# A change to a kernel

A Trainium2 kernel in Tile. Each change is traced through the code before it is run; then its result is given, and at the end why.

## The inputs

From the reference program:

~~~python
D_MODEL = 1024
BATCH = 1
SEQ = 1024
DEPTH = 2
N_EVEN = (DEPTH + 1) // 2
N_ODD = DEPTH // 2
QBLK = 128
EPS = 1e-6
MASK_VALUE = -1e30
A_WIDTH = D_MODEL // 2
A_HEAD_DIM = 64
A_HEADS = A_WIDTH // (2 * A_HEAD_DIM)
B_WIDTH = D_MODEL - A_WIDTH
POOL_WINDOWS = (2, 4, 8, 16)
B_GROUPS = len(POOL_WINDOWS)
B_GROUP_DIM = B_WIDTH // B_GROUPS
AB_IN = 3 * A_WIDTH + B_WIDTH
C_HEAD_DIM = 64
C_Q_HEADS = D_MODEL // C_HEAD_DIM
C_KV_HEADS = 2
C_GROUP = C_Q_HEADS // C_KV_HEADS
C_WINDOW = 128
C_IN = (C_Q_HEADS + 2 * C_KV_HEADS) * C_HEAD_DIM
D_FF = 2816
CONV_W = 3
kernel_name = "hybrid_diffattn_pool_swa_sink_convffn"
_drawn_inputs = setup_inputs
def setup_inputs(seed: int = 0) -> dict:
    key = jax.random.key(seed)
    ks = jax.random.split(key, 24)
    f32 = jnp.float32
    nrm = lambda k, shape, s: jax.random.normal(k, shape, f32) * s
    return {
        "x": nrm(ks[0], (BATCH, SEQ, D_MODEL), 1.0),
        "ab_norm": 1.0 + nrm(ks[1], (N_EVEN, D_MODEL), 0.02),
        "ab_w_in": nrm(ks[2], (N_EVEN, D_MODEL, AB_IN), D_MODEL ** -0.5),
        "a_q_norm": 1.0 + nrm(ks[3], (N_EVEN, A_HEAD_DIM), 0.02),
        "a_k_norm": 1.0 + nrm(ks[4], (N_EVEN, A_HEAD_DIM), 0.02),
        "a_lambda": nrm(ks[5], (N_EVEN, 4, A_HEAD_DIM), 0.1),
        "a_sub_norm": 1.0 + nrm(ks[6], (N_EVEN, 2 * A_HEAD_DIM), 0.02),
        "b_w_group": nrm(ks[7], (N_EVEN, B_GROUPS, B_GROUP_DIM, B_GROUP_DIM), B_GROUP_DIM ** -0.5),
        "b_scale": 1.0 + nrm(ks[8], (N_EVEN, B_WIDTH), 0.1),
        "ab_w_out": nrm(ks[9], (N_EVEN, A_WIDTH + B_WIDTH, D_MODEL), (A_WIDTH + B_WIDTH) ** -0.5),
        "c_norm": 1.0 + nrm(ks[10], (N_ODD, D_MODEL), 0.02),
        "c_w_in": nrm(ks[11], (N_ODD, D_MODEL, C_IN), D_MODEL ** -0.5),
        "c_q_norm": 1.0 + nrm(ks[12], (N_ODD, C_HEAD_DIM), 0.02),
        "c_k_norm": 1.0 + nrm(ks[13], (N_ODD, C_HEAD_DIM), 0.02),
        "c_sinks": nrm(ks[14], (N_ODD, C_Q_HEADS), 0.5),
        "c_w_out": nrm(ks[15], (N_ODD, C_Q_HEADS * C_HEAD_DIM, D_MODEL), (C_Q_HEADS * C_HEAD_DIM) ** -0.5),
        "f_norm": 1.0 + nrm(ks[16], (DEPTH, D_MODEL), 0.02),
        "f_w_up": nrm(ks[17], (DEPTH, D_MODEL, 2 * D_FF), D_MODEL ** -0.5),
        "f_conv": nrm(ks[18], (DEPTH, CONV_W, 2 * D_FF), CONV_W ** -0.5),
        "f_conv_b": nrm(ks[19], (DEPTH, 2 * D_FF), 0.02),
        "f_w_down": nrm(ks[20], (DEPTH, D_FF, D_MODEL), D_FF ** -0.5),
    }
def setup_inputs(seed=0):
    import zlib
    import numpy as np
    out = dict(_drawn_inputs(seed))
    spreads = {}
    factors = {'a_q_norm': 5.07,
     'a_k_norm': 6.421,
     'a_sub_norm': 5.006,
     'c_norm': 8.0,
     'c_q_norm': 8.0,
     'c_k_norm': 8.0,
     'f_norm': 3.395,
     'f_conv_b': 3.419,
     'c_sinks': 64.0}
    for name, (base, spread) in spreads.items():
        noise = np.random.default_rng([zlib.crc32(name.encode()), seed]).standard_normal(out[name].shape)
        drawn = base * np.exp(spread * noise) if base else spread * noise
        out[name] = __import__('jax').numpy.asarray(drawn.astype(out[name].dtype))
    for name, factor in factors.items():
        out[name] = (out[name] * factor).astype(out[name].dtype)
    return out
~~~

## The kernel

This version passes the check below. Parts that the changes do not touch are left out, as marked.

~~~python
import math
from contextlib import ExitStack
import numpy as np
import concourse.bacc as _bacc
import concourse.bass as bass
import concourse.tile as tile
from concourse import mybir
from concourse.bass_utils import run_bass_kernel_spmd as _run
from concourse._compat import with_exitstack
F32 = mybir.dt.float32
F32R = mybir.dt.float32r
I32 = mybir.dt.int32
AF = mybir.ActivationFunctionType
ALU = mybir.AluOpType
AX = mybir.AxisListType
P = 128
D = 1024
S = 1024
ND = D // P
NB = S // P
HALF = 512
NF = 22
EPS = 1e-6
BIG = 1e30
AH = 4
LAM_INIT = 0.8 - 0.6 * math.exp(-0.3 * 0)
WINDOWS = (2, 4, 8, 16)
NG = 4
PAR_NORM = 0
PAR_AQ, PAR_AK, PAR_SUB, PAR_CQ, PAR_CK = 32, 33, 34, 35, 36
PAR_BS = 37
PAR_SINK = 41
PAR_N = 57
class Trunk:
    def __init__(self, ctx, tc, I, out):
        self.tc, self.nc, self.I, self.out = tc, tc.nc, I, out
        mk = lambda name, bufs, **k: ctx.enter_context(tc.tile_pool(name=name, bufs=bufs, **k))
        self.pc = mk("const", 1)
        self.pa = mk("acts", 1)
        self.pw = mk("weights", 1)
        self.pt = mk("small", 4)
        self.ps = mk("psum", 1, space=bass.MemoryType.PSUM)
        self.pd = mk("spill", 1, space=bass.MemoryType.DRAM)
        self.n = 0
    BUFS = {"x": 8, "xg": 16, "g": 10, "t": 5, "wr": 2, "ws": 6}
    def big(self, tag, dt=F32, shape=(P, 1024)):
        self.n += 1
        return self.pa.tile(list(shape), dt, name=f"{tag}_{self.n}", tag=tag, bufs=self.BUFS[tag])
    def half(self, dt=F32, shape=(P, 512)):
        self.n += 1
        return self.pa.tile(list(shape), dt, name=f"hf_{self.n}", tag="hf", bufs=4)
    def small(self, cols, tag, dt=F32, bufs=2):
        self.n += 1
        return self.pt.tile([P, cols], dt, name=f"{tag}_{self.n}", tag=tag, bufs=bufs)
    BANKS = {"s": 3, "q": 3, "d": 2}
    def bank(self, tag="q"):
        self.n += 1
        return self.ps.tile([P, 512], F32, name=f"ps{tag}_{self.n}", tag="ps" + tag, bufs=self.BANKS[tag])
    def mm3(self, out, pairs):
        k = 0
        n = 3 * len(pairs)
        for (ah, al), (bh, bl) in pairs:
            for a, b in ((ah, bh), (ah, bl), (al, bh)):
                self.nc.tensor.matmul(out, a, b, start=(k == 0), stop=(k == n - 1))
                k += 1
    def urgent(self):
        return self.tc.high_priority(offset=4000)
    def split(self, raw, hi, lo, eng=None):
        nc = self.nc
        nc.scalar.activation(hi, raw, AF.Copy)
        (eng or nc.vector).tensor_tensor(out=lo, in0=raw, in1=hi.bitcast(F32), op=ALU.subtract)
# ... lines 72 to 80 left out
    @staticmethod
    def drain(gen):
        for _ in gen:
            pass
    def load_split(self, src, tag="ws", shape=(P, 1024)):
        nc = self.nc
        raw = self.big("wr", F32, shape)
        nc.sync.dma_start(raw[:], src)
        hi = self.big(tag, F32R, shape)
        lo = self.big(tag, F32R, shape)
        with self.urgent():
            self.split(raw[:], hi[:], lo[:], nc.gpsimd)
        return hi, lo
    def rsqrt(self, out, z, cols):
        nc = self.nc
        seed = self.small(cols, "seed", I32)
        nc.vector.tensor_scalar(seed[:], z.bitcast(I32), -0.5, float(0x5F3759DF), ALU.mult, ALU.add)
        zh = self.small(cols, "zh")
        nc.vector.tensor_scalar(zh[:], z, -0.5, None, ALU.mult)
        y = seed[:].bitcast(F32)
        for it in range(3):
            t = self.small(cols, "nt")
            nc.vector.tensor_tensor(out=t[:], in0=y, in1=y, op=ALU.mult)
            nc.vector.tensor_tensor(out=t[:], in0=t[:], in1=zh[:], op=ALU.mult)
            if it < 2:
                yn = self.small(cols, "ny")
                dst = yn[:]
            else:
                dst = out
            nc.vector.scalar_tensor_tensor(
                out=dst, in0=t[:], scalar=1.5, in1=y, op0=ALU.add, op1=ALU.mult)
            y = dst
    def setup(self):
        nc, I = self.nc, self.I
        c = lambda name, cols, dt=F32: self.pc.tile([P, cols], dt, name=name, tag=name)
        self.par = c("par", PAR_N)
        nc.sync.dma_start(self.par[:], I["params"])
        self.idn = c("idn", P)
        nc.sync.dma_start(self.idn[:], I["ident"])
        self.cnt = c("cnt", 16)
        nc.sync.dma_start(self.cnt[:], I["counts"])
        nc.vector.reciprocal(self.cnt[:], self.cnt[:])
        self.gq = c("gq", 2)
        nc.vector.tensor_scalar(self.gq[:, 0:1], self.par[:, PAR_AQ:PAR_AQ + 1], -0.125, None, ALU.mult)
        nc.vector.tensor_scalar(self.gq[:, 1:2], self.par[:, PAR_CQ:PAR_CQ + 1], -0.125, None, ALU.mult)
        self.subg = c("subg", 1)
        nc.vector.tensor_scalar(
            self.subg[:], self.par[:, PAR_SUB:PAR_SUB + 1], 1.0 - LAM_INIT, None, ALU.mult)
        self.nsink = c("nsink", 16)
        nc.vector.tensor_scalar(
            self.nsink[:], self.par[:, PAR_SINK:PAR_SINK + 16], -1.0, None, ALU.mult)
        lam = self.half()
        nc.sync.dma_start(lam[:, :256], I["lam"])
        lp = lam[:, :256].rearrange("p (a b d) -> p a b d", a=2, b=2)
        pv = lam[:, 256:384].rearrange("p (a d) -> p a d", a=2)
        nc.vector.tensor_tensor(out=pv, in0=lp[:, :, 0, :], in1=lp[:, :, 1, :], op=ALU.mult)
        ls = c("lamsum", 2)
        nc.vector.tensor_reduce(ls[:], pv, axis=AX.X, op=ALU.add)
        le = c("lamexp", 2)
        nc.scalar.activation(le[:], ls[:], AF.Exp)
        self.neglam = c("neglam", 1)
        nc.vector.scalar_tensor_tensor(
            out=self.neglam[:], in0=le[:, 1:2], scalar=LAM_INIT, in1=le[:, 0:1],
            op0=ALU.subtract, op1=ALU.subtract)
        self.conv = []
        for l in range(2):
            t = c(f"conv{l}", 2 * NF * 4)
            nc.sync.dma_start(t[:], I["conv"][l])
            self.conv.append(t)
    def norm_begin(self, idx):
        self.nidx = idx
        self.nxg = [(self.big("xg", F32R), self.big("xg", F32R)) for _ in range(ND)]
        self.nacc = [None, None]
        self.nr = self.small(NB, "r", bufs=2)
        self.nrbc = self.big("rbc")
    BUFS["rbc"] = 1
    def norm_feed(self, d, h, x):
        nc = self.nc
        sl = slice(h * HALF, (h + 1) * HALF)
        g = self.par[:, PAR_NORM + 8 * self.nidx + d:PAR_NORM + 8 * self.nidx + d + 1]
        hi, lo = self.nxg[d]
# ... lines 162 to 164 left out
        sq = self.half()
# ... lines 166 to 171 left out
    def norm_stats(self, h):
        nc = self.nc
        acc = self.nacc[h]
        pt = self.bank()
        for b in range(4):
            nc.tensor.transpose(pt[:, b * P:(b + 1) * P], acc[:, b * P:(b + 1) * P], self.idn[:])
        ms = self.small(4, "ms")
# ... lines 179 to 184 left out
        for b in range(4):
            nc.tensor.matmul(
                pb[:, b * P:(b + 1) * P],
                self.nr[:, 4 * h + b:4 * h + b + 1].to_broadcast([P, P]), self.idn[:],
                start=True, stop=True)
        nc.scalar.activation(self.nrbc[:, h * HALF:(h + 1) * HALF], pb[:], AF.Copy)
    def norm_done(self):
        return self.nxg, self.nr, self.nrbc
    def contract(self, ws, gs, x, after=None):
        nc = self.nc
        for h in range(2):
            for d in range(ND):
                yield 0.65 * len(ws)
                po = self.bank("dq"[d % 2])
                self.mm3(po[:], [((wh[:, d * P:(d + 1) * P], wl[:, d * P:(d + 1) * P]), g(h))
                                 for (wh, wl), g in zip(ws, gs)])
                xs = x[d][:, h * HALF:(h + 1) * HALF]
                with self.urgent():
                    nc.vector.tensor_tensor(out=xs, in0=po[:], in1=xs, op=ALU.add)
                if after is not None:
                    after(d, h, xs)
            if after is not None:
                after(None, h, None)
    def ffn(self, layer, x, norm, after):
        nc, I = self.nc, self.I
        xg, r, rbc = norm
        conv = self.conv[layer]
        def up_weights(i):
            return [self.load_split(I["w_up"][layer, 2 * i + k]) for k in range(2)]
        def convolve(ps, f):
            cw = lambda k: conv[:, 4 * f + k:4 * f + k + 1]
            hr = self.big("t")
            for h in range(2):
                sl = slice(h * HALF, (h + 1) * HALF)
                nc.vector.tensor_tensor(out=hr[:, sl], in0=ps[h][:], in1=rbc[:, sl], op=ALU.mult)
            c = self.big("t")
            nc.scalar.activation(c[:], hr[:], AF.Identity, bias=cw(3), scale=cw(2))
            nc.vector.scalar_tensor_tensor(
                out=c[:, 1:], in0=hr[:, :S - 1], scalar=cw(1), in1=c[:, 1:], op0=ALU.mult, op1=ALU.add)
            nc.vector.scalar_tensor_tensor(
                out=c[:, 2:], in0=hr[:, :S - 2], scalar=cw(0), in1=c[:, 2:], op0=ALU.mult, op1=ALU.add)
            return c
        def up(i, w):
            pss = [[None, None], [None, None]]
            order = [(0, 0), (1, 0), (0, 1), (1, 1)] if i == 0 else [(0, 0), (0, 1), (1, 0), (1, 1)]
            for k, h in order:
                wh, wl = w[k]
                sl = slice(h * HALF, (h + 1) * HALF)
                pss[k][h] = self.bank("s")
                self.mm3(pss[k][h][:], [((wh[:, d * P:(d + 1) * P], wl[:, d * P:(d + 1) * P]),
                                          (xg[d][0][:, sl], xg[d][1][:, sl])) for d in range(ND)])
            cg = convolve(pss[0], 2 * i)
            th = self.big("t")
            nc.scalar.activation(th[:], cg[:], AF.Tanh, scale=0.5)
            nc.vector.scalar_tensor_tensor(
                out=th[:], in0=th[:], scalar=1.0, in1=cg[:], op0=ALU.add, op1=ALU.mult)
            cu = convolve(pss[1], 2 * i + 1)
            nc.vector.scalar_tensor_tensor(
                out=cu[:], in0=th[:], scalar=0.5, in1=cu[:], op0=ALU.mult, op1=ALU.mult)
            gh, gl = self.big("g", F32R), self.big("g", F32R)
            self.split(cu[:], gh[:], gl[:])
            return gh, gl
        def acc(g):
            gh, gl = g
            return lambda h: (gh[:, h * HALF:(h + 1) * HALF], gl[:, h * HALF:(h + 1) * HALF])
        w = up_weights(0)
        pend = None
        gs = []
        for i in range(NF):
            wn = up_weights(i + 1) if i + 1 < NF else None
            gs.append(up(i, w))
            w = wn
            if pend is not None and i % 2 == 0:
                self.down(layer, pend, acc, x, None)
                pend = None
            if len(gs) == 2:
                pend = (i - 1, gs)
                gs = []
        self.down(layer, pend, acc, x, after)
    def down(self, layer, pend, acc, x, after):
        i0, gs = pend
        ws = [self.load_split(self.I["w_down"][layer, i0 + k], tag="g") for k in range(len(gs))]
        self.drain(self.contract(ws, [acc(g) for g in gs], x, after))
    def in_weights(self, src):
        return [self.load_split(src[k], shape=(P, 4, 256)) for k in range(2)]
    def in_tokens(self, w, xg, b):
        po = self.bank("d")
        out = po[:, 0:256]
        n = 0
        for d in range(ND):
            wh, wl = w[d // 4]
            xh, xl = (t[:, b * P:(b + 1) * P] for t in xg[d])
            for a, m in ((xh, wh), (xh, wl), (xl, wh)):
                self.nc.tensor.matmul(out, a, m[:, d % 4, :], start=(n == 0), stop=(n == 23))
                n += 1
        return out
    def head_stats(self, po, ncol, ms, raw):
        nc = self.nc
        with self.urgent():
            nc.scalar.activation(raw, po, AF.Copy)
            self.n += 1
            sq = self.pt.tile([P, 256], F32, name=f"sqq_{self.n}", tag="sqq", bufs=2)
            nc.scalar.activation(sq[:, :ncol], po, AF.Square)
            nc.vector.tensor_reduce(
                ms, sq[:, :ncol].rearrange("p (g e) -> p g e", e=64), axis=AX.X, op=ALU.add)
    def head_norm(self, ms, r, k, raws, blocks):
        nc = self.nc
        cols = NB * k
        msv = ms[:].rearrange("p (b k) -> p b k", k=k)
        rb = r[:, :, None].to_broadcast([P, NB, k])
        z = self.small(cols, "hz")
        zv = z[:].rearrange("p (b k) -> p b k", k=k)
        nc.vector.tensor_tensor(out=zv, in0=msv, in1=rb, op=ALU.mult)
        nc.vector.tensor_tensor(out=zv, in0=zv, in1=rb, op=ALU.mult)
        nc.vector.tensor_scalar(z[:], z[:], 1.0 / 64, EPS, ALU.mult, ALU.add)
        R = self.small(cols, "hr")
        self.rsqrt(R[:], z[:], cols)
        Rv = R[:].rearrange("p (b k) -> p b k", k=k)
        nc.vector.tensor_tensor(out=Rv, in0=Rv, in1=rb, op=ALU.mult)
        for i, raw in enumerate(raws):
            v = raw[:].rearrange("p (b k e) -> p b k e", b=blocks, k=k)
            nc.vector.tensor_tensor(
                out=v, in0=v,
                in1=Rv[:, i * blocks:(i + 1) * blocks, :, None].to_broadcast([P, blocks, k, 64]),
                op=ALU.mult)
    def stack_q(self, get, gain, dst0, dst1):
        nc = self.nc
        for h in range(2):
            pt = self.bank()
            for b in range(4):
                nc.tensor.transpose(pt[:, b * P:(b + 1) * P], get(4 * h + b), self.idn[:])
            sl = slice(h * HALF, (h + 1) * HALF)
            for m, dst in enumerate((dst0, dst1)):
                src = pt[m * 64:(m + 1) * 64, :]
                gm = gain[m * 64:(m + 1) * 64, :]
                nc.scalar.activation(dst[0:64, sl], src, AF.Copy, scale=gm)
                nc.vector.scalar_tensor_tensor(
                    out=dst[64:128, sl], in0=src, scalar=gm, in1=dst[0:64, sl].bitcast(F32),
                    op0=ALU.mult, op1=ALU.subtract)
    def stack_k(self, get, gain, dsts):
        nc = self.nc
        for h in range(2):
            pt = self.bank()
            for b in range(4):
                nc.tensor.transpose(pt[:, b * P:(b + 1) * P], get(4 * h + b), self.idn[:])
            sl = slice(h * HALF, (h + 1) * HALF)
            for m, (dh, dl) in enumerate(dsts):
                src = pt[m * 64:(m + 1) * 64, :]
                gm = gain[m * 64:(m + 1) * 64, :]
                for q in range(2):
                    rows = slice(q * 64, (q + 1) * 64)
                    nc.scalar.activation(dh[rows, sl], src, AF.Copy, scale=gm)
                    nc.vector.scalar_tensor_tensor(
                        out=dl[rows, sl], in0=src, scalar=gm, in1=dh[0:64, sl].bitcast(F32),
                        op0=ALU.mult, op1=ALU.subtract)
    def project_qk(self, w, norm, raws):
        xg, r, _ = norm
        raws += [self.big("x"), self.big("x")]
        ms = self.small(NB * 4, "hms", bufs=2)
        for b in range(NB):
            po = self.in_tokens(w, xg, b)
            self.head_stats(po, 256, ms[:, 4 * b:4 * b + 4],
                            raws[b // 4][:, (b % 4) * 256:(b % 4 + 1) * 256])
            if b == NB - 1:
                self.head_norm(ms, r, 4, raws, 4)
            yield 2.6
    def project_v(self, w, norm, raws):
        xg, r, _ = norm
        raws += [self.big("x"), self.big("x")]
        for b in range(NB):
            po = self.in_tokens(w, xg, b)
            with self.urgent():
                self.nc.scalar.activation(
                    raws[b // 4][:, (b % 4) * 256:(b % 4 + 1) * 256], po, AF.Copy, scale=r[:, b:b + 1])
            yield 2.6
    def split_v(self, raws):
        vs = []
        for i in range(4):
            v = self.big("g", F32R, (P, 2, 2, 2, P))
            src = raws[i // 2][:, (i % 2) * 512:(i % 2 + 1) * 512].rearrange("p (b h e) -> p b h e", b=2, h=2)
            for b in range(2):
                hi, lo = v[:, b, :, 0, :], v[:, b, :, 1, :]
                self.split(src[:, b], hi, lo)
            vs.append(v)
        return vs
    def a_attend(self, h, raws, vs, o):
        nc, I = self.nc, self.I
        tab = self.big("t")
        nc.sync.dma_start(tab[:], I["tab_a"][h])
        q = [self.big("g", F32R) for _ in range(2)]
        k = [(self.big("g", F32R), self.big("g", F32R)) for _ in range(2)]
        get = lambda o: (lambda b: raws[b // 4][:, (b % 4) * 256 + o:(b % 4) * 256 + o + P])
        self.stack_q(get(0), self.gq[:, 0:1], *q)
        self.stack_k(get(P), self.par[:, PAR_AK:PAR_AK + 1], k)
        yield 8.0
        ms = self.small(NB, "oms")
        r0 = self.small(NB, "r0")
        for j in range(NB):
            n = (j + 1) * P
            l = self.small(2, "l")
            ps = []
            for m in range(2):
                p = self.big("t")
                low = 3e38
                for c in range(0, n, HALF):
                    w = min(HALF, n - c)
                    e = max(w, 256)
                    s = self.bank("s")
                    for t, kk in enumerate(k[m]):
                        nc.tensor.matmul(s[:, :e], q[m][:, j * P:(j + 1) * P], kk[:, c:c + e],
                                         start=(t == 0), stop=(t == 1))
                    mn = self.small(1, "mn")
                    nc.vector.tensor_tensor_reduce(
                        out=p[:, c:c + w], in0=s[:, :w], in1=tab[:, S - n + c:S - n + c + w],
                        scale=1.0, scalar=low, op0=ALU.add, op1=ALU.min, accum_out=mn[:])
                    low = mn[:]
                nc.scalar.activation(p[:, :n], p[:, :n], AF.Exp, bias=mn[:], scale=-1.0,
                                     accum_out=l[:, m:m + 1])
                ps.append(p)
                yield 0.3 + 0.14 * (j + 1)
            rl = self.small(2, "rl")
            nc.vector.reciprocal(rl[:], l[:])
            nc.vector.tensor_copy(r0[:, j:j + 1], rl[:, 0:1])
# ... lines 408 to 415 left out
            for c in range(0, n, HALF):
# ... lines 417 to 421 left out
                th, tl = self.half(F32R), self.half(F32R)
                self.split(pt[:, :w], th[:, :w], tl[:, :w])
                for kb in range(w // P):
                    b = c // P + kb
                    v = vs[b // 2][:, b % 2, h % 2].rearrange("p t e -> p (t e)")
                    for t, tt in enumerate((th, tl)):
                        nc.tensor.matmul(po[:, :256], tt[:, kb * P:(kb + 1) * P], v,
                                         start=(b == 0 and t == 0), stop=(b == j and t == 1))
            ob = o[:, j * P:(j + 1) * P]
            nc.vector.tensor_reduce(
                ob, po[:, :256].rearrange("p (t e) -> p e t", t=2), axis=AX.X, op=ALU.add)
            self.n += 1
            sq = self.pt.tile([P, 256], F32, name=f"sqq_{self.n}", tag="sqq", bufs=2)
            nc.scalar.activation(sq[:, :P], ob, AF.Square, accum_out=ms[:, j:j + 1])
            yield 0.8 + 0.28 * (j + 1)
        z = self.small(NB, "oz")
        nc.vector.tensor_tensor(out=z[:], in0=ms[:], in1=r0[:], op=ALU.mult)
        nc.vector.tensor_tensor(out=z[:], in0=z[:], in1=r0[:], op=ALU.mult)
        nc.vector.tensor_scalar(z[:], z[:], 1.0 / P, EPS, ALU.mult, ALU.add)
        R = self.small(NB, "oR")
        self.rsqrt(R[:], z[:], NB)
        nc.vector.tensor_tensor(out=R[:], in0=R[:], in1=r0[:], op=ALU.mult)
        ov = o[:].rearrange("p (b e) -> p b e", b=NB)
        nc.vector.tensor_tensor(
            out=ov, in0=ov, in1=R[:, :, None].to_broadcast([P, NB, P]), op=ALU.mult)
# ... lines 447 to 451 left out
        yield 3.0
    def a_pool(self, g, w, wg, norm, dst):
        nc = self.nc
        xg, _, rbc = norm
        wh, wl = w
        u = self.big("x")
        for h in range(2):
            sl = slice(h * HALF, (h + 1) * HALF)
            pu = self.bank("s")
            self.mm3(pu[:], [((wh[:, d * P:(d + 1) * P], wl[:, d * P:(d + 1) * P]),
                              (xg[d][0][:, sl], xg[d][1][:, sl])) for d in range(ND)])
            nc.vector.tensor_tensor(out=u[:, sl], in0=pu[:], in1=rbc[:, sl], op=ALU.mult)
        win = WINDOWS[g]
        s, step = u, 1
        while step < win:
            t = self.big("t")
            nc.vector.tensor_tensor(out=t[:, step:], in0=s[:, step:], in1=s[:, :S - step], op=ALU.add)
            nc.scalar.activation(t[:, :step], s[:, :step], AF.Copy)
            s, step = t, 2 * step
        nc.vector.tensor_tensor(
            out=s[:, :win - 1], in0=s[:, :win - 1], in1=self.cnt[:, :win - 1], op=ALU.mult)
        nc.vector.scalar_tensor_tensor(
            out=s[:, win - 1:], in0=s[:, win - 1:], scalar=1.0 / win, in1=u[:, win - 1:],
            op0=ALU.mult, op1=ALU.subtract)
        nc.vector.tensor_tensor(
            out=s[:, :win - 1], in0=s[:, :win - 1], in1=u[:, :win - 1], op=ALU.subtract)
        ph, pl = self.big("g", F32R), self.big("g", F32R)
        self.split(s[:], ph[:], pl[:])
        m = self.big("t")
        gh, gl = (t[:, g * P:(g + 1) * P] for t in wg)
        for h in range(2):
            sl = slice(h * HALF, (h + 1) * HALF)
            po = self.bank()
            self.mm3(po[:], [((gh, gl), (ph[:, sl], pl[:, sl]))])
            nc.scalar.activation(m[:, sl], po[:], AF.Copy, scale=self.par[:, PAR_BS + g:PAR_BS + g + 1])
        nc.sync.dma_start(dst, m[:])
    def load_x(self, src):
        x = [self.big("x") for _ in range(ND)]
        for h in range(2):
            for d in range(ND):
                sl = slice(h * HALF, (h + 1) * HALF)
                self.nc.sync.dma_start(x[d][:, sl], src[d * P:(d + 1) * P, sl])
        return x
    def halves(self, t):
        hi, lo = t
        return lambda h: (hi[:, h * HALF:(h + 1) * HALF], lo[:, h * HALF:(h + 1) * HALF])
    def split_mix(self, m, tag):
        hi, lo = self.big(tag, F32R), self.big(tag, F32R)
        self.split(m[:], hi[:], lo[:], self.nc.gpsimd)
        return hi, lo
    def layer_a(self, norm, bd, after):
        I = self.I
        nc = self.nc
        raw = self.half()
        nc.sync.dma_start(raw[:], I["w_group"])
        wg = (self.half(F32R), self.half(F32R))
        self.split(raw[:], wg[0][:], wg[1][:])
        w = self.load_split(I["a_u"][0])
        for g in range(4):
            wn = self.load_split(I["a_u"][g + 1]) if g < 3 else self.in_weights(I["a_qk"][0])
            self.a_pool(g, w, wg, norm, bd[g * P:(g + 1) * P, :])
            w = wn
        qk = [[] for _ in range(AH)]
        va, vb = [], []
        wv = self.in_weights(I["a_v"][0])
        self.drain(self.project_qk(w, norm, qk[0]))
        w = self.in_weights(I["a_qk"][1])
        self.drain(self.project_v(wv, norm, va))
        def dense():
            wn = self.in_weights(I["a_v"][1])
            yield from self.project_qk(w, norm, qk[1])
            w2 = self.in_weights(I["a_qk"][2])
            yield from self.project_v(wn, norm, vb)
            w3 = self.in_weights(I["a_qk"][3])
            yield from self.project_qk(w2, norm, qk[2])
            yield from self.project_qk(w3, norm, qk[3])
        side = dense()
        mixes = []
        vs = self.split_v(va)
        for h in range(AH - 1):
            mixes.append(self.big("x"))
            if h == 2:
                vs = self.split_v(vb)
            self.weave(self.a_attend(h, qk[h], vs, mixes[h]), side, (0.95, 0.95, 0.8)[h])
        self.drain(side)
        def project_out():
            am = [self.split_mix(mixes[i], "xg") for i in range(2)]
            m2.append(self.split_mix(mixes[2], "xg"))
            x.extend(self.load_x(I["xT"]))
            yield from self.contract([self.load_split(I["a_out"][i]) for i in range(2)],
                                     [self.halves(m) for m in am], x)
            for k in (4, 6):
                ws = [self.load_split(I["a_out"][k + i]) for i in range(2)]
                bm = []
                for i in range(2):
                    raw = self.big("wr")
                    nc.sync.dma_start(raw[:], bd[(k - 4 + i) * P:(k - 3 + i) * P, :])
                    bm.append(self.split_mix(raw, "xg"))
                yield from self.contract(ws, [self.halves(m) for m in bm], x)
        x, m2 = [], []
        side = project_out()
        o3 = self.big("rbc")
        self.weave(self.a_attend(3, qk[3], vs, o3), side, 1.3)
        m3 = self.split_mix(o3, "g")
        ws = [self.load_split(I["a_out"][2 + i]) for i in range(2)]
        self.drain(side)
        self.norm_begin(1)
        self.drain(self.contract(ws, [self.halves(m) for m in (m2[0], m3)], x, after))
        return x
    def c_project_kv(self, w, norm):
        nc = self.nc
        xg, r, _ = norm
        raw = self.big("x")
        ms = self.small(NB * 2, "hms2", bufs=2)
        vh, vl = self.big("g", F32R), self.big("g", F32R)
        for b in range(NB):
            po = self.in_tokens(w, xg, b)
            sl = slice(b * P, (b + 1) * P)
            self.head_stats(po[:, :P], P, ms[:, 2 * b:2 * b + 2], raw[:, sl])
            nc.scalar.activation(vh[:, sl], po[:, P:], AF.Copy, scale=r[:, b:b + 1])
            nc.vector.scalar_tensor_tensor(
                out=vl[:, sl], in0=po[:, P:], scalar=r[:, b:b + 1], in1=vh[:, sl].bitcast(F32),
                op0=ALU.mult, op1=ALU.subtract)
        self.head_norm(ms, r, 2, [raw], NB)
        k = [(self.big("g", F32R), self.big("g", F32R)) for _ in range(2)]
        self.stack_k(lambda b: raw[:, b * P:(b + 1) * P], self.par[:, PAR_CK:PAR_CK + 1], k)
        return k, (vh, vl)
    def c_attend(self, g, raws, k, v, o):
        nc, I = self.nc, self.I
        tab = self.big("t")
        nc.sync.dma_start(tab[:], I["tab_c"][g])
        tabv = tab[:].rearrange("p (i c) -> p i c", i=4)
        q = [self.big("g", F32R) for _ in range(4)]
        for t in range(2):
            get = lambda b: raws[b // 4][:, (b % 4) * 256 + t * P:(b % 4) * 256 + (t + 1) * P]
            self.stack_q(get, self.gq[:, 1:2], q[t], q[2 + t])
        yield 5.0
        for j in range(NB):
            p = self.big("t")
            sv = [self.bank("s") for _ in range(2)]
            pv = p[:].rearrange("p (i c) -> p i c", i=4)
            c0 = 0 if j == 0 else (j - 1) * P
            w = P if j == 0 else 2 * P
            mn = self.small(4, "cmn")
            l = self.small(4, "cl")
            for i in range(4):
                for t, kk in enumerate(k[i // 2]):
                    nc.tensor.matmul(sv[i // 2][:, (i % 2) * 256:(i % 2 + 1) * 256], q[i][:, j * P:(j + 1) * P], kk[:, c0:c0 + 256],
                                     start=(t == 0), stop=(t == 1))
                nc.vector.tensor_tensor_reduce(
                    out=pv[:, i, :w], in0=sv[i // 2][:, (i % 2) * 256:(i % 2) * 256 + w], in1=tabv[:, i, 256 - w:], scale=1.0,
                    scalar=self.nsink[:, 4 * g + i:4 * g + i + 1], op0=ALU.add, op1=ALU.min,
                    accum_out=mn[:, i:i + 1])
                nc.scalar.activation(pv[:, i, :w], pv[:, i, :w], AF.Exp, bias=mn[:, i:i + 1],
                                     scale=-1.0, accum_out=l[:, i:i + 1])
            es = self.small(4, "es")
            nc.vector.tensor_tensor(
                out=es[:], in0=mn[:], in1=self.par[:, PAR_SINK + 4 * g:PAR_SINK + 4 * g + 4], op=ALU.add)
            nc.scalar.activation(es[:], es[:], AF.Exp)
            nc.vector.tensor_tensor(out=l[:], in0=l[:], in1=es[:], op=ALU.add)
# ... lines 612 to 639 left out
    def layer_c(self, norm, xd, after):
        I = self.I
        k, v = self.c_project_kv(self.in_weights(I["c_kv"]), norm)
        qs = [[] for _ in range(NG)]
        w0 = self.in_weights(I["c_q"][0])
        self.drain(self.project_qk(w0, norm, qs[0]))
        def dense():
            for g in range(1, NG):
                yield from self.project_qk(self.in_weights(I["c_q"][g]), norm, qs[g])
# ... lines 649 to 663 left out
        def project_out():
            sp.extend(split_o(os[g], "xg") for g in range(NG - 1))
            x.extend(self.load_x(xd))
            for g in range(NG - 1):
                ws = [self.load_split(I["c_out"][2 * g + t]) for t in range(2)]
                yield from self.contract(ws, sp[g], x)
# ... lines 670 to 673 left out
        ws = [self.load_split(I["c_out"][6 + t]) for t in range(2)]
# ... lines 675 to 677 left out
        return x
    def feed(self, spill=None):
        def after(d, h, xs):
            if d is None:
                self.norm_stats(h)
            else:
                self.norm_feed(d, h, xs)
                if spill is not None:
                    self.nc.sync.dma_start(spill[d * P:(d + 1) * P, h * HALF:(h + 1) * HALF], xs)
        return after
    def run(self):
        self.setup()
        xd = self.pd.tile([D, S], F32, name="xd", tag="xd")
        x = self.load_x(self.I["xT"])
        self.norm_begin(0)
        f = self.feed()
        for h in range(2):
            for d in range(ND):
                f(d, h, x[d][:, h * HALF:(h + 1) * HALF])
            f(None, h, None)
        bd = self.pd.tile([512, S], F32, name="bd", tag="bd")
        x = self.layer_a(self.norm_done(), bd, self.feed())
        norm = self.norm_done()
        self.ffn_last(0, x, norm, 2, self.feed(xd))
        x = self.layer_c(self.norm_done(), xd, self.feed())
        norm = self.norm_done()
        def store(d, h, xs):
            if d is not None:
                self.nc.sync.dma_start(
                    self.out[d * P:(d + 1) * P, h * HALF:(h + 1) * HALF], xs)
        self.ffn(1, x, norm, store)
    def ffn_last(self, layer, x, norm, idx, after):
        started = []
        def wrapped(d, h, xs):
            if not started:
                started.append(1)
                self.norm_begin(idx)
            after(d, h, xs)
        self.ffn(layer, x, norm, wrapped)
@with_exitstack
def trunk_kernel(ctx: ExitStack, tc: tile.TileContext, I, out):
    Trunk(ctx, tc, I, out).run()
def _constants():
# ... lines 721 to 734 left out
    counts = np.tile(np.arange(1, 17, dtype=np.float32)[None], (P, 1))
    return tab_a, tab_c.reshape(NG, P, 1024), counts, np.eye(P, dtype=np.float32)
def kernel(x, ab_norm, ab_w_in, a_q_norm, a_k_norm, a_lambda, a_sub_norm, b_w_group, b_scale,
           ab_w_out, c_norm, c_w_in, c_q_norm, c_k_norm, c_sinks, c_w_out,
           f_norm, f_w_up, f_conv, f_conv_b, f_w_down):
    A = lambda a: np.asarray(a)
    C = np.ascontiguousarray
    x, ab_w_in, c_w_in = A(x), A(ab_w_in), A(c_w_in)
    f_w_up, f_w_down, f_conv, f_conv_b = A(f_w_up), A(f_w_down), A(f_conv), A(f_conv_b)
    cols = lambda v: A(v).reshape(-1, P).T
# ... lines 745 to 750 left out
        cols(b_scale), row(A(c_sinks)[0][heads])], axis=1)
    def chunks(w, n):
        return w.reshape(ND, P, -1, n).transpose(2, 1, 0, 3)
# ... lines 754 to 757 left out
    a_u = chunks(wa[:, 1536:], P).reshape(4, P, 1024)
    wc = c_w_in[0]
    order = [hd for g in range(NG) for hd in (2 * g, 8 + 2 * g, 2 * g + 1, 9 + 2 * g)]
# ... lines 761 to 769 left out
    conv = cw.reshape(2, 4, 2, NF, P).transpose(0, 4, 3, 2, 1).reshape(2, P, NF * 2 * 4)
# ... lines 771 to 783 left out
    for i, (k, v) in enumerate(ins.items()):
        aps[k] = nc.dram_tensor(f"in_{i}_dram", v.shape, mybir.dt.from_np(v.dtype), kind="ExternalInput").ap()
    out = nc.dram_tensor("out_0_dram", (D, S), F32, kind="ExternalOutput").ap()
# ... lines 787 to 792 left out
~~~

## The check

Each version is built for the chip and then run in the instruction-level simulator with its race detector on. The run must end, and the outputs must be finite and agree with the reference within bounds. A version can fail by a data race, a semaphore race, a deadlock, NaN or inf, wrong values, a read of memory that it has not written, or a refusal by the build. The simulator fills memory that was never written with NaN and refuses most reads of bytes that still belong to an earlier tile. Tile gives a tile its slot at its first write; tiles of one tag take their slots in the order in which the code first writes them, while other ready work may be reordered; a deadlock over slots is found when the kernel is built.

## Change 1, to the kernel above

~~~diff
--- before.py
+++ after.py
@@ -42,7 +42,7 @@
         self.ps = mk("psum", 1, space=bass.MemoryType.PSUM)
         self.pd = mk("spill", 1, space=bass.MemoryType.DRAM)
         self.n = 0
-    BUFS = {"x": 8, "xg": 16, "g": 10, "t": 5, "wr": 2, "ws": 6}
+    BUFS = {"x": 8, "xg": 16, "g": 9, "t": 5, "wr": 2, "ws": 8}
     def big(self, tag, dt=F32, shape=(P, 1024)):
         self.n += 1
         return self.pa.tile(list(shape), dt, name=f"{tag}_{self.n}", tag=tag, bufs=self.BUFS[tag])
@@ -93,13 +93,13 @@
         return hi, lo
     def rsqrt(self, out, z, cols):
         nc = self.nc
-        seed = self.small(cols, "seed", I32)
+        seed = self.small(cols, "seed", I32, bufs=1)
         nc.vector.tensor_scalar(seed[:], z.bitcast(I32), -0.5, float(0x5F3759DF), ALU.mult, ALU.add)
-        zh = self.small(cols, "zh")
+        zh = self.small(cols, "zh", bufs=1)
         nc.vector.tensor_scalar(zh[:], z, -0.5, None, ALU.mult)
         y = seed[:].bitcast(F32)
         for it in range(3):
-            t = self.small(cols, "nt")
+            t = self.small(cols, "nt", bufs=1)
             nc.vector.tensor_tensor(out=t[:], in0=y, in1=y, op=ALU.mult)
             nc.vector.tensor_tensor(out=t[:], in0=t[:], in1=zh[:], op=ALU.mult)
             if it < 2:
@@ -142,11 +142,6 @@
         nc.vector.scalar_tensor_tensor(
             out=self.neglam[:], in0=le[:, 1:2], scalar=LAM_INIT, in1=le[:, 0:1],
             op0=ALU.subtract, op1=ALU.subtract)
-        self.conv = []
-        for l in range(2):
-            t = c(f"conv{l}", 2 * NF * 4)
-            nc.sync.dma_start(t[:], I["conv"][l])
-            self.conv.append(t)
     def norm_begin(self, idx):
         self.nidx = idx
         self.nxg = [(self.big("xg", F32R), self.big("xg", F32R)) for _ in range(ND)]
@@ -192,8 +187,10 @@
         return self.nxg, self.nr, self.nrbc
     def contract(self, ws, gs, x, after=None):
         nc = self.nc
-        for h in range(2):
-            for d in range(ND):
+        order = [(d, h) for d in range(ND) for h in range(2)]
+        if after is not None:
+            order = [(d, h) for h in range(2) for d in range(ND)]
+        for d, h in order:
                 yield 0.65 * len(ws)
                 po = self.bank("dq"[d % 2])
                 self.mm3(po[:], [((wh[:, d * P:(d + 1) * P], wl[:, d * P:(d + 1) * P]), g(h))
@@ -203,12 +200,14 @@
                     nc.vector.tensor_tensor(out=xs, in0=po[:], in1=xs, op=ALU.add)
                 if after is not None:
                     after(d, h, xs)
-            if after is not None:
-                after(None, h, None)
+                    if d == ND - 1:
+                        after(None, h, None)
     def ffn(self, layer, x, norm, after):
         nc, I = self.nc, self.I
         xg, r, rbc = norm
-        conv = self.conv[layer]
+        self.n += 1
+        conv = self.pc.tile([P, 8 * NF], F32, name=f"conv_{self.n}", tag="conv", bufs=1)
+        nc.sync.dma_start(conv[:], I["conv"][layer])
         def up_weights(i):
             return [self.load_split(I["w_up"][layer, 2 * i + k]) for k in range(2)]
         def convolve(ps, f):
@@ -277,27 +276,25 @@
             for a, m in ((xh, wh), (xh, wl), (xl, wh)):
                 self.nc.tensor.matmul(out, a, m[:, d % 4, :], start=(n == 0), stop=(n == 23))
                 n += 1
-        return out
-    def head_stats(self, po, ncol, ms, raw):
+        return out, po[:, 256:]
+    def head_stats(self, po, sq, ms, raw):
         nc = self.nc
         with self.urgent():
             nc.scalar.activation(raw, po, AF.Copy)
-            self.n += 1
-            sq = self.pt.tile([P, 256], F32, name=f"sqq_{self.n}", tag="sqq", bufs=2)
-            nc.scalar.activation(sq[:, :ncol], po, AF.Square)
+            nc.scalar.activation(sq, po, AF.Square)
             nc.vector.tensor_reduce(
-                ms, sq[:, :ncol].rearrange("p (g e) -> p g e", e=64), axis=AX.X, op=ALU.add)
+                ms, sq.rearrange("p (g e) -> p g e", e=64), axis=AX.X, op=ALU.add)
     def head_norm(self, ms, r, k, raws, blocks):
         nc = self.nc
         cols = NB * k
         msv = ms[:].rearrange("p (b k) -> p b k", k=k)
         rb = r[:, :, None].to_broadcast([P, NB, k])
-        z = self.small(cols, "hz")
+        z = self.small(cols, "hz", bufs=1)
         zv = z[:].rearrange("p (b k) -> p b k", k=k)
         nc.vector.tensor_tensor(out=zv, in0=msv, in1=rb, op=ALU.mult)
         nc.vector.tensor_tensor(out=zv, in0=zv, in1=rb, op=ALU.mult)
         nc.vector.tensor_scalar(z[:], z[:], 1.0 / 64, EPS, ALU.mult, ALU.add)
-        R = self.small(cols, "hr")
+        R = self.small(cols, "hr", bufs=1)
         self.rsqrt(R[:], z[:], cols)
         Rv = R[:].rearrange("p (b k) -> p b k", k=k)
         nc.vector.tensor_tensor(out=Rv, in0=Rv, in1=rb, op=ALU.mult)
@@ -307,43 +304,46 @@
                 out=v, in0=v,
                 in1=Rv[:, i * blocks:(i + 1) * blocks, :, None].to_broadcast([P, blocks, k, 64]),
                 op=ALU.mult)
-    def stack_q(self, get, gain, dst0, dst1):
+    def stack_q(self, get, gain, dsts):
         nc = self.nc
         for h in range(2):
             pt = self.bank()
             for b in range(4):
                 nc.tensor.transpose(pt[:, b * P:(b + 1) * P], get(4 * h + b), self.idn[:])
             sl = slice(h * HALF, (h + 1) * HALF)
-            for m, dst in enumerate((dst0, dst1)):
-                src = pt[m * 64:(m + 1) * 64, :]
-                gm = gain[m * 64:(m + 1) * 64, :]
-                nc.scalar.activation(dst[0:64, sl], src, AF.Copy, scale=gm)
+            for m, dst in enumerate(dsts):
+                rows, other = slice(m * 64, (m + 1) * 64), slice((1 - m) * 64, (2 - m) * 64)
+                nc.scalar.activation(dst[rows, sl], pt[rows, :], AF.Copy, scale=gain[rows, :])
                 nc.vector.scalar_tensor_tensor(
-                    out=dst[64:128, sl], in0=src, scalar=gm, in1=dst[0:64, sl].bitcast(F32),
+                    out=dst[other, sl], in0=pt[rows, :], scalar=gain[rows, :], in1=dst[rows, sl].bitcast(F32),
                     op0=ALU.mult, op1=ALU.subtract)
-    def stack_k(self, get, gain, dsts):
+    def stack_k(self, get, gain, his, lo):
         nc = self.nc
         for h in range(2):
             pt = self.bank()
             for b in range(4):
                 nc.tensor.transpose(pt[:, b * P:(b + 1) * P], get(4 * h + b), self.idn[:])
             sl = slice(h * HALF, (h + 1) * HALF)
-            for m, (dh, dl) in enumerate(dsts):
-                src = pt[m * 64:(m + 1) * 64, :]
-                gm = gain[m * 64:(m + 1) * 64, :]
-                for q in range(2):
-                    rows = slice(q * 64, (q + 1) * 64)
-                    nc.scalar.activation(dh[rows, sl], src, AF.Copy, scale=gm)
-                    nc.vector.scalar_tensor_tensor(
-                        out=dl[rows, sl], in0=src, scalar=gm, in1=dh[0:64, sl].bitcast(F32),
-                        op0=ALU.mult, op1=ALU.subtract)
+            for m, hi in enumerate(his):
+                rows, other = slice(m * 64, (m + 1) * 64), slice((1 - m) * 64, (2 - m) * 64)
+                nc.scalar.activation(hi[rows, sl], pt[rows, :], AF.Copy, scale=gain[rows, :])
+                nc.scalar.activation(hi[other, sl], pt[rows, :], AF.Copy, scale=gain[rows, :])
+                nc.vector.scalar_tensor_tensor(
+                    out=lo[rows, sl], in0=pt[rows, :], scalar=gain[rows, :], in1=hi[rows, sl].bitcast(F32),
+                    op0=ALU.mult, op1=ALU.subtract)
+    def scores(self, out, m, q, k, qs, ks):
+        nc = self.nc
+        his, lo = k
+        rows = slice(m * 64, (m + 1) * 64)
+        nc.tensor.matmul(out, q[:, qs], his[m][:, ks], start=True, stop=False)
+        nc.tensor.matmul(out, q[rows, qs], lo[rows, ks], start=False, stop=True)
     def project_qk(self, w, norm, raws):
         xg, r, _ = norm
         raws += [self.big("x"), self.big("x")]
         ms = self.small(NB * 4, "hms", bufs=2)
         for b in range(NB):
-            po = self.in_tokens(w, xg, b)
-            self.head_stats(po, 256, ms[:, 4 * b:4 * b + 4],
+            po, sq = self.in_tokens(w, xg, b)
+            self.head_stats(po, sq, ms[:, 4 * b:4 * b + 4],
                             raws[b // 4][:, (b % 4) * 256:(b % 4 + 1) * 256])
             if b == NB - 1:
                 self.head_norm(ms, r, 4, raws, 4)
@@ -352,7 +352,7 @@
         xg, r, _ = norm
         raws += [self.big("x"), self.big("x")]
         for b in range(NB):
-            po = self.in_tokens(w, xg, b)
+            po, _ = self.in_tokens(w, xg, b)
             with self.urgent():
                 self.nc.scalar.activation(
                     raws[b // 4][:, (b % 4) * 256:(b % 4 + 1) * 256], po, AF.Copy, scale=r[:, b:b + 1])
@@ -372,10 +372,10 @@
         tab = self.big("t")
         nc.sync.dma_start(tab[:], I["tab_a"][h])
         q = [self.big("g", F32R) for _ in range(2)]
-        k = [(self.big("g", F32R), self.big("g", F32R)) for _ in range(2)]
+        k = ([self.big("g", F32R) for _ in range(2)], self.big("g", F32R))
         get = lambda o: (lambda b: raws[b // 4][:, (b % 4) * 256 + o:(b % 4) * 256 + o + P])
-        self.stack_q(get(0), self.gq[:, 0:1], *q)
-        self.stack_k(get(P), self.par[:, PAR_AK:PAR_AK + 1], k)
+        self.stack_q(get(0), self.gq[:, 0:1], q)
+        self.stack_k(get(P), self.par[:, PAR_AK:PAR_AK + 1], *k)
         yield 8.0
         ms = self.small(NB, "oms")
         r0 = self.small(NB, "r0")
@@ -390,9 +390,7 @@
                     w = min(HALF, n - c)
                     e = max(w, 256)
                     s = self.bank("s")
-                    for t, kk in enumerate(k[m]):
-                        nc.tensor.matmul(s[:, :e], q[m][:, j * P:(j + 1) * P], kk[:, c:c + e],
-                                         start=(t == 0), stop=(t == 1))
+                    self.scores(s[:, :e], m, q[m], k, slice(j * P, (j + 1) * P), slice(c, c + e))
                     mn = self.small(1, "mn")
                     nc.vector.tensor_tensor_reduce(
                         out=p[:, c:c + w], in0=s[:, :w], in1=tab[:, S - n + c:S - n + c + w],
@@ -430,9 +428,7 @@
             ob = o[:, j * P:(j + 1) * P]
             nc.vector.tensor_reduce(
                 ob, po[:, :256].rearrange("p (t e) -> p e t", t=2), axis=AX.X, op=ALU.add)
-            self.n += 1
-            sq = self.pt.tile([P, 256], F32, name=f"sqq_{self.n}", tag="sqq", bufs=2)
-            nc.scalar.activation(sq[:, :P], ob, AF.Square, accum_out=ms[:, j:j + 1])
+            nc.scalar.activation(po[:, 256:384], ob, AF.Square, accum_out=ms[:, j:j + 1])
             yield 0.8 + 0.28 * (j + 1)
         z = self.small(NB, "oz")
         nc.vector.tensor_tensor(out=z[:], in0=ms[:], in1=r0[:], op=ALU.mult)
@@ -499,14 +495,13 @@
         hi, lo = self.big(tag, F32R), self.big(tag, F32R)
         self.split(m[:], hi[:], lo[:], self.nc.gpsimd)
         return hi, lo
-    def layer_a(self, norm, bd, after):
+    def layer_a(self, w, norm, bd, after):
         I = self.I
         nc = self.nc
         raw = self.half()
         nc.sync.dma_start(raw[:], I["w_group"])
         wg = (self.half(F32R), self.half(F32R))
         self.split(raw[:], wg[0][:], wg[1][:])
-        w = self.load_split(I["a_u"][0])
         for g in range(4):
             wn = self.load_split(I["a_u"][g + 1]) if g < 3 else self.in_weights(I["a_qk"][0])
             self.a_pool(g, w, wg, norm, bd[g * P:(g + 1) * P, :])
@@ -562,19 +557,19 @@
         nc = self.nc
         xg, r, _ = norm
         raw = self.big("x")
-        ms = self.small(NB * 2, "hms2", bufs=2)
+        ms = self.small(NB * 2, "hms", bufs=2)
         vh, vl = self.big("g", F32R), self.big("g", F32R)
         for b in range(NB):
-            po = self.in_tokens(w, xg, b)
+            po, sq = self.in_tokens(w, xg, b)
             sl = slice(b * P, (b + 1) * P)
-            self.head_stats(po[:, :P], P, ms[:, 2 * b:2 * b + 2], raw[:, sl])
+            self.head_stats(po[:, :P], sq[:, :P], ms[:, 2 * b:2 * b + 2], raw[:, sl])
             nc.scalar.activation(vh[:, sl], po[:, P:], AF.Copy, scale=r[:, b:b + 1])
             nc.vector.scalar_tensor_tensor(
                 out=vl[:, sl], in0=po[:, P:], scalar=r[:, b:b + 1], in1=vh[:, sl].bitcast(F32),
                 op0=ALU.mult, op1=ALU.subtract)
         self.head_norm(ms, r, 2, [raw], NB)
-        k = [(self.big("g", F32R), self.big("g", F32R)) for _ in range(2)]
-        self.stack_k(lambda b: raw[:, b * P:(b + 1) * P], self.par[:, PAR_CK:PAR_CK + 1], k)
+        k = ([self.big("g", F32R) for _ in range(2)], self.big("g", F32R))
+        self.stack_k(lambda b: raw[:, b * P:(b + 1) * P], self.par[:, PAR_CK:PAR_CK + 1], *k)
         return k, (vh, vl)
     def c_attend(self, g, raws, k, v, o):
         nc, I = self.nc, self.I
@@ -584,7 +579,7 @@
         q = [self.big("g", F32R) for _ in range(4)]
         for t in range(2):
             get = lambda b: raws[b // 4][:, (b % 4) * 256 + t * P:(b % 4) * 256 + (t + 1) * P]
-            self.stack_q(get, self.gq[:, 1:2], q[t], q[2 + t])
+            self.stack_q(get, self.gq[:, 1:2], (q[t], q[2 + t]))
         yield 5.0
         for j in range(NB):
             p = self.big("t")
@@ -595,9 +590,8 @@
             mn = self.small(4, "cmn")
             l = self.small(4, "cl")
             for i in range(4):
-                for t, kk in enumerate(k[i // 2]):
-                    nc.tensor.matmul(sv[i // 2][:, (i % 2) * 256:(i % 2 + 1) * 256], q[i][:, j * P:(j + 1) * P], kk[:, c0:c0 + 256],
-                                     start=(t == 0), stop=(t == 1))
+                self.scores(sv[i // 2][:, (i % 2) * 256:(i % 2 + 1) * 256], i // 2, q[i], k,
+                            slice(j * P, (j + 1) * P), slice(c0, c0 + 256))
                 nc.vector.tensor_tensor_reduce(
                     out=pv[:, i, :w], in0=sv[i // 2][:, (i % 2) * 256:(i % 2) * 256 + w], in1=tabv[:, i, 256 - w:], scale=1.0,
                     scalar=self.nsink[:, 4 * g + i:4 * g + i + 1], op0=ALU.add, op1=ALU.min,
@@ -686,6 +680,7 @@
                     self.nc.sync.dma_start(spill[d * P:(d + 1) * P, h * HALF:(h + 1) * HALF], xs)
         return after
     def run(self):
+        w = self.load_split(self.I["a_u"][0])
         self.setup()
         xd = self.pd.tile([D, S], F32, name="xd", tag="xd")
         x = self.load_x(self.I["xT"])
@@ -696,7 +691,7 @@
                 f(d, h, x[d][:, h * HALF:(h + 1) * HALF])
             f(None, h, None)
         bd = self.pd.tile([512, S], F32, name="bd", tag="bd")
-        x = self.layer_a(self.norm_done(), bd, self.feed())
+        x = self.layer_a(w, self.norm_done(), bd, self.feed())
         norm = self.norm_done()
         self.ffn_last(0, x, norm, 2, self.feed(xd))
         x = self.layer_c(self.norm_done(), xd, self.feed())
~~~

### Trace

1. The diff, hunk by hunk.
 - `BUFS`: tag "g" goes from 10 to 9 slots and "ws" from 6 to 8, at 4 KiB per slot.
 - `rsqrt`: seed, zh and nt go to one buffer. `head_norm`: hz and hr go to one.
 - `setup`/`ffn`: two constant conv tiles become one tile of tag "conv", loaded at the start of each `ffn`.
 - `contract`: the order is d outer when `after` is None, h outer otherwise. `after(None, h, None)` moves inside, at d == ND - 1.
 - `in_tokens`/`head_stats`/`a_attend`: squares go to unused columns of the same PSUM bank. Tag sqq goes.
 - `stack_q`/`stack_k`/`scores`: new operand layout; K takes three "g" tiles instead of four.
 - `layer_a`/`run`: the first a_u load moves before `setup`.
 - `c_project_kv`: "hms2" becomes "hms".

2. SBUF space, in bytes per partition with 32-byte padding. The big tags are x 8, xg 16, g 9, t 5, wr 2, ws 8 and rbc 1, which is 49 slots of 4096 = 200704. Adding hf at 4 × 2048 gives 208896. Constants: par 256, idn 512, cnt 64, gq 32, subg 32, nsink 64, lamsum 32, lamexp 32, neglam 32 and conv 704 make 1760. Printed small tags: r 64, seed/zh/nt 384, ny 256, ms 64, hms 256, hz/hr 256, and oms, r0, l, mn, rl, oz, oR, cmn, cl, es at 64 each make 640, for 1920. The total is 212576. The Trainium skill gives about 208 KiB usable per partition, so a few hundred bytes remain. Left-out lines of norm_stats, a_attend and c_attend may add small tags, so the exact total cannot be formed. Change against the passing version: +4096 for g and ws, less 704 (conv), 2048 (sqq), 128 (hms2) and 640 (five halved tags) = +576. This is tight but not shown to overflow.

3. `rsqrt` with one buffer: does any tile need its own slot twice? `t` of "nt" is made in trip 0, read by the `scalar_tensor_tensor` of trip 0, and only then first written again in trip 1. Seed is read last in trip 0. The sequence is a chain on VectorE, so each reuse has its release before it.

4. `scores` algebra. For m = 0, `dst[rows]` (0..63) holds the rounded q and `dst[other]` (64..127) the remainder. `his[0]` holds the rounded k on both halves, so the first matmul gives qh·kh + ql·kh. The second takes rows 0..63 of q and lo, giving qh·kl. For m = 1 the rows are 64..127 throughout, and `lo[64:128]` is written there by the m = 1 pass. The term ql·kl is dropped, as in `mm3`. Every byte read is written: both row halves over both `h`. Both matmul operands start at partition 64 for m = 1, an allowed row tile.

5. Squares in PSUM. `in_tokens` uses columns 0..255 of its bank, and `po[:, 256:]` is otherwise idle. ScalarE writes fp32 there, a 4-byte dtype, after the group's matmuls, and VectorE then reads one PSUM input. Tile serializes same-bank accesses of two engines. For c_kv `sq[:, :P]` is columns 256..383, fully written before the reduce. In `a_attend`, the write to `po[:, 256:384]` follows the reduce of columns 0..255; the allocation of `po` is in left-out lines.

6. `contract` order. With `after` set the order is h outer, d inner, and d = 7 calls `after(7, h, xs)` then `after(None, h, None)`, the old sequence. Without it, (0,0),(0,1),(1,0)…; each (d, h) is visited once. Bank tag `"dq"[d % 2]` then repeats twice in a row; "d" has 2 and "q" has 3, evacuated by the add. This closes.

7. conv: `nc.sync.dma_start(conv[:], I["conv"][layer])` precedes `convolve`. Its 176 columns = 8·22. The second layer's tile waits for the first layer's last reader, which needs nothing of layer 1.

8. "g" in attention, 9 slots. Layer A: `split_v` 4, q 2, k 3 = 9. Layer C: vh, vl 2, k 3, q 4 = 9. The three-tile K is exactly what pays for the lost slot here.

9. "g" in `ffn`: does it also need at most 9? It takes "g" in two places: `gh, gl = self.big("g", F32R), self.big("g", F32R)` in `up`, and `self.load_split(self.I["w_down"][layer, i0 + k], tag="g")` in `down`. Neither is changed.
 - i = 0: `gs.append(up(0, w))`, two tiles, g0h and g0l.
 - i = 1: g1h and g1l; `len(gs) == 2`, so `pend = (0, gs)`. Four live.
 - i = 2: `gs.append(up(i, w))` runs before the test, so g2h and g2l make six. Then `i % 2 == 0`, and `down` loads two weights: w0h, w0l, w1h, w1l. These are writes 7, 8, 9 and 10.

10. Can the tenth, w1l, obtain a slot? Tiles of one tag are first written in code order, so g2h and g2l precede the weights. A slot must be freed by one of the nine.
 - g0 and g1 are read by every one of the 16 (d, h) groups of this `contract`.
 - Each group's `mm3` includes the pair of `ws[1]`, whose third product reads `al` = w1l, so no group can stop or be evacuated without w1l. Even if matmuls ran ahead, po comes from 2 + 3 banks, and 16 groups cannot be open at once.
 - w0h, w0l and w1h are read by the same 16 groups.
 - g2 is read only by the `down` at i = 4, whose own weights come after w1l in the tag's order.
 So w1l waits for a release that waits for w1l. With 10 slots all ten fit, which is why the earlier version built.

11. Does an earlier layer's tile alter this? Before `ffn`, attention and m3 tiles are released by their last readers, which do not depend on `ffn`, leaving nine free slots at best. The cycle is independent of schedule. A middle trip repeats it: i = 12 holds pend (10, 11), up(12) and four weights, ten again.

12. Remaining: "ws" at 8 only relaxes waiting, `up_weights` holding 4 plus 4. The early a_u load reads only its DRAM input; `w` reaches `layer_a` by argument.

13. Weighing. The space total is close, with an unseen remainder, and could be refused first only if left-out small tags pass the few hundred bytes that remain. The slot cycle in `down` at i = 2 is certain from the printed lines: ten simultaneously needed "g" tiles, nine slots. The forecast is a deadlock over slots, found when the kernel is built.

Verdict before the run: it deadlocks (chance of passing: 4 in 100).

### Result

The version deadlocked.

~~~text
DeadlockException: Deadlock detected!
Tile conv_2532_13809 (needed by I-13810, InstDMACopy from kernel.py::210) is waiting for a slot of tag 'conv' of pool 'const' (bufs=1); all of that tag's slots are held by conv_1063_4909.
Tile psd_1131_5369 (needed by I-5370, InstMatmult from kernel.py::64) is waiting for a slot of tag 'psd' of pool 'psum' (bufs=2); all of that tag's slots are held by psd_1127_5337, psd_1128_5345.
Tile psq_1134_5393 (needed by I-5394, InstMatmult from kernel.py::64) is waiting for a slot of tag 'psq' of pool 'psum' (bufs=3); all of that tag's slots are held by psq_1129_5353, psq_1130_5361, psq_1133_5385.
Tile g_1126_5334 (needed by I-5336, InstTensorTensor from kernel.py::71) is waiting for a slot of tag 'g' of pool 'acts' (bufs=9); all of that tag's slots are held by g_1085_5053, g_1086_5054, g_1102_5187, g_1103_5188, g_1119_5321, g_1120_5322, g_1122_5327, g_1123_5328, g_1125_5333.
Tile wr_1180_5739 (needed by I-5740, InstDMACopy from kernel.py::88) is waiting for a slot of tag 'wr' of pool 'acts' (bufs=2); all of that tag's slots are held by wr_1124_5331, wr_1177_5733.
If the tiles on a line above must be live at the same time, raise bufs= for their tag or give some of them another tag.
  line 782, in kernel: with tile.TileContext(nc, schedule_with_timeline_sim=True) as tc:
~~~

## Trying a fix

Steps 9 and 10 found this fault. `g_1126` is their tenth tile, w1l. The nine printed holders are `g_1085`, `g_1086`, `g_1102`, `g_1103`, `g_1119`, `g_1120` for g0 to g2, and `g_1122`, `g_1123`, `g_1125` for the weights. The `conv`, `psd`, `psq` and `wr` lines follow from it.

~~~diff
--- before.py
+++ after.py
@@ -263,5 +263,5 @@
     def down(self, layer, pend, acc, x, after):
         i0, gs = pend
-        ws = [self.load_split(self.I["w_down"][layer, i0 + k], tag="g") for k in range(len(gs))]
+        ws = [self.load_split(self.I["w_down"][layer, i0 + k], tag="ws") for k in range(len(gs))]
         self.drain(self.contract(ws, [acc(g) for g in gs], x, after))
     def in_weights(self, src):
~~~

In `ffn`, "g" now peaks at six before a `down` that needs no more of it. "ws" needs four tiles for the next `up` and four for `down`, exactly its 8 slots, once the current `up` has released its own. Later weights wait only on earlier work. Bytes stay the same, and "g" keeps 9. The risks are the exact "ws" count and a fault in layer C or the left-out lines that the deadlock hid. Chance of passing: 83 in 100.

The patched version passed the check.

The pass confirms that "ws" holds the `down` weights within its 8 slots and that the printed and left-out lines together finish; the patched version was not run on a chip. The patch cures the fault for the check and keeps every line of the change. At an even trip i that runs `down`, it gives up the early load of the `up` weights for trip i + 2: the `down` weights and those of trip i + 1 fill the 8 slots, so that load now waits until some of these are released. Raising "g" to 10 with "ws" at 7 costs equal bytes, untested.

## Why change 1 failed

The rule comes from the code and the message: when tiles of one tag must be alive together, the tag needs a slot for each, or a slot is awaited whose release depends on the waiting tile. Before the change "g" had ten slots: for the four activation tiles and four weight tiles of `down`, and for the two tiles of the `up` just before it, with none to spare. The lower count matched attention's three-tile K but not `ffn`, whose `tag="g"` loads stayed.

On a chip. The build stops while the instructions are being ordered, so no program exists and nothing reaches a chip.

The trace in hindsight. Steps 9 and 10 decided the verdict, and they hold.

Step 2's sum recounts to 212576, a few hundred bytes below the about 208 KiB, and left unseen small tags open. The patched version has the same pools and slot counts and passed, so its space does fit. Step 7's reading of conv also holds: the second conv tile waited only because layer 0 never finished. The rearranged scores, the squares in PSUM and the `contract` order stand in the patched version too, which passed with them together; no run tested any of them alone. Step 5 touched left-out lines, without bearing on the finding. No second fault showed.

To carry over. When a change lowers the slot count of a shared tag because one phase now needs fewer tiles, count the tiles alive together in every other phase using that tag, including weights loaded under it by a `tag=` argument.
